# A change to a kernel

A Trainium2 kernel in Tile for eight cores. Each change is traced through the code before it is run; then its result is given, and at the end why.

## The inputs

From the reference program:

~~~python
D_MODEL = 2048
BATCH = 1
SEQ = 256
DEPTH = 2
SB_HEADS = 8
SB_HEAD_DIM = 128
SB_WIDTH = SB_HEADS * SB_HEAD_DIM
QUERY_BLOCK = 128
SSM_WIDTH = D_MODEL // 4
SSM_GROUP = 16
SSM_GROUPS = SSM_WIDTH // SSM_GROUP
SSM_STATE = 64
SCAN_CHUNK = 128
DT_MIN = 1e-3
DT_MAX = 1e-1
MEM_TOKENS = 256
MEM_HEADS = 4
MEM_HEAD_DIM = 128
MEM_WIDTH = MEM_HEADS * MEM_HEAD_DIM
N_BRANCHES = 3
IN_WIDTH = 3 * SB_WIDTH + SSM_WIDTH + MEM_WIDTH + N_BRANCHES * D_MODEL
D_FF = ((8 * D_MODEL + 3 * 256 - 1) // (3 * 256)) * 256
DN_ALPHA = (2 * DEPTH) ** 0.25
DN_BETA = (8 * DEPTH) ** -0.25
LN_EPS = 1e-5
kernel_name = "hybrid_sb_s5_mem_deepnorm"
~~~

The reference program's inputs, by name, type and shape, before any split over the cores:

~~~text
x: bfloat16 [1, 256, 2048]
mem: bfloat16 [1, 256, 2048]
w_in: bfloat16 [2, 2048, 10240]
b_in: bfloat16 [2, 10240]
sb_w_out: bfloat16 [2, 1024, 2048]
ssm_lambda_re: bfloat16 [2, 32, 64]
ssm_lambda_im: bfloat16 [2, 32, 64]
ssm_log_dt: bfloat16 [2, 32]
ssm_b_re: bfloat16 [2, 32, 64, 16]
ssm_b_im: bfloat16 [2, 32, 64, 16]
ssm_c_re: bfloat16 [2, 32, 16, 64]
ssm_c_im: bfloat16 [2, 32, 16, 64]
ssm_d: bfloat16 [2, 512]
ssm_w_glu: bfloat16 [2, 512, 1024]
ssm_w_out: bfloat16 [2, 512, 2048]
mem_w_kv: bfloat16 [2, 2048, 1024]
mem_w_out: bfloat16 [2, 512, 2048]
w_o: bfloat16 [2, 2048, 2048]
ln1_g: bfloat16 [2, 2048]
ln1_b: bfloat16 [2, 2048]
ffn_w_gate_up: bfloat16 [2, 2048, 11264]
ffn_w_down: bfloat16 [2, 5632, 2048]
ln2_g: bfloat16 [2, 2048]
ln2_b: bfloat16 [2, 2048]
~~~

## The kernel

This version passes the check below. Parts that the changes do not touch are left out, as marked.

~~~python
from contextlib import ExitStack
import concourse.bass as bass
import concourse.tile as tile
from concourse import mybir
BF = mybir.dt.bfloat16
F32 = mybir.dt.float32
I32 = mybir.dt.int32
AL = mybir.AluOpType
AF = mybir.ActivationFunctionType
X = mybir.AxisListType.X
ALL = ("core_a", "core_b", "hbm")
GROUPS = [list(range(8))]
D = 2048
ALPHA = 4.0 ** 0.25
EPS = 1e-5
FF = 5632
FFC = 704
TWO_PI = 6.2831845
INV_2PI = 0.15915494309189535
MAGIC = 12582912.0
SCALE = 128.0 ** -0.5
def input_shard_spec():
# ... lines 23 to 38 left out
def kernel(tc, ins, outs):
    nc = tc.nc
    V, S, PE, G, SP = nc.vector, nc.scalar, nc.tensor, nc.gpsimd, nc.sync
# ... lines 42 to 44 left out
    half = pid // 4
    with (
        nc.allow_non_contiguous_dma(reason="small parameter loads"),
        tc.sbuf_pool(name="const", bufs=1) as cp,
        tc.sbuf_pool(name="wts", bufs=1) as wp,
        tc.sbuf_pool(name="act", bufs=1) as ap,
        tc.sbuf_pool(name="tmp", bufs=2) as tp,
        tc.psum_pool(name="acc", bufs=6) as pacc,
        tc.psum_pool(name="ptr", bufs=2) as ptr,
    ):
        ctx = ExitStack()
        EN = mybir.EngineType
        ctx.enter_context(tc.manual_schedule(engines={EN.PE}))
        bulk = []
        DEPTH = 3
        def load1(dst, src):
            i = SP.dma_start(out=dst, in_=src)
            if len(bulk) >= DEPTH:
                tc.add_manual_dep(
                    i.ins, bulk[-DEPTH].ins.name,
                    mybir.DependencyInfo(mybir.DependencyClass.Sync, mybir.DependencyReason.DATA),
                    reason="few loads in flight",
                )
            bulk.append(i)
        def load(dst, src, step=None):
            n = dst.shape[1]
            step = step or n
            for k in range(0, n, step):
                load1(dst[:, k:k + step], src[:, k:k + step])
        def exchange(dst, src, stream, **pattern):
            with tc.collective(replica_groups=GROUPS, shared_outs=[dst], sems=1, stream=stream) as cc:
                inc = cc.remote_dma_broadcast_einops(dst, src, remote_sem=cc.sems[0], **pattern)
                cc.wait_inc(cc.sems[0], inc, acquire=[dst])
        def acc(name="acc"):
            return pacc.tile([128, 512], F32, name=name, tag="acc")
        xnat = ap.tile([128, 4, D], BF, name="xnat", tag="hbuf")
        boot = wp.tile([128, 2, 4096], BF, name="boot", tag="wdn")
# ... lines 82 to 84 left out
        ident = cp.tile([128, 128], BF, name="ident")
# ... lines 86 to 88 left out
        mth = cp.tile([128, 128], F32, name="mth")
# ... lines 90 to 92 left out
        jvi = cp.tile([128, 42], I32, name="jvi")
        G.iota(jvi[:, 0:9], pattern=[[1, 9]], base=0, channel_multiplier=0)
        G.iota(jvi[:, 9:42], pattern=[[1, 33]], base=-1, channel_multiplier=0)
        jv = cp.tile([128, 42], F32, name="jv")
        V.tensor_copy(jv[:], jvi[:])
        same = cp.tile([128, 8, 16], F32, name="same")
# ... lines 99 to 105 left out
        nhalf = cp.tile([128, 1], F32, name="nhalf")
        V.memset(nhalf[:], -0.5)
        ones = cp.tile([128, 1], F32, name="ones")
        V.memset(ones[:], 1.0)
        W = [dict(), dict()]
        def win(l):
            return ins["w_in"][l].rearrange("(k p) e -> p k e", p=128)
        def load_u(l):
            t = W[l]["u"] = wp.tile([128, 16, 64], BF, name="wu", tag="wu")
            load(t[:], win(l)[:, :, bass.ds(pid * 64 + 3072, 64)])
        def load_qkv(l, which):
            if "qkv" not in W[l]:
                W[l]["qkv"] = wp.tile([128, 3, 16, 128], BF, name="wqkv", tag="wqkv")
            for t in which:
                load(W[l]["qkv"][:, t], win(l)[:, :, bass.ds(pid * 128 + 1024 * t, 128)], 8)
        def load_kv(l):
            t = W[l]["kv"] = wp.tile([128, 16, 128], BF, name="wkv", tag="wkv")
            load(t[:], ins["mem_w_kv"][l].rearrange("(p k) e -> p k e", k=16))
        def load_qm(l):
            t = W[l]["qm"] = wp.tile([128, 16, 128], BF, name="wqm", tag="wqm")
            load(t[:], win(l)[:, :, bass.ds(head * 128 + 3584, 128)], 8)
        def load_gate(l, b):
            t = W[l][f"g{b}"] = wp.tile([128, 16, 256], BF, name=f"wg{b}", tag=f"wg{b}")
            load(t[:], win(l)[:, :, bass.ds(pid * 256 + 4096 + 2048 * b, 256)], 4)
        def load_small(l):
            w = W[l]
            blk = ap.tile([128, 40, 256], BF, name="wsmall", tag="hbuf")
            w["glu"] = blk[0:64, 0:8, :]
            glu = ins["ssm_w_glu"][l].rearrange("(r p) e -> p r e", p=64)
            load(blk[0:64, 0:8, 0:128], glu[:, :, bass.ds(head * 128, 128)])
            load(blk[0:64, 0:8, 128:256], glu[:, :, bass.ds(head * 128 + 512, 128)])
            w["sb"] = blk[:, 8:16, :]
            load(w["sb"], ins["sb_w_out"][l].rearrange("(k p) e -> p k e", p=128), 4)
            w["mem"] = blk[:, 20:24, :]
            load(w["mem"], ins["mem_w_out"][l].rearrange("(k p) e -> p k e", p=128))
            w["ssm"] = blk[:, 16:20, :]
            load(w["ssm"], ins["ssm_w_out"][l].rearrange("(k p) e -> p k e", p=128))
            w["o"] = blk[:, 24:40, :].rearrange("p (j n) e -> p j (n e)", j=2)
            for j in range(2):
                for n in range(0, D, 1024):
                    load1(w["o"][:, j, n:n + 1024], ins["w_o"][l][j * 128:j * 128 + 128, n:n + 1024])
        def load_gu(l, blocks):
            src = ins["ffn_w_gate_up"][l].rearrange("(k p) e -> p k e", p=128)
            for b in blocks:
                if b < 2:
                    for i, n in enumerate(("gate", "up")):
                        t = W[l][f"{n}{b}"] = wp.tile([128, 16, 256], BF, name=f"w{n}{b}", tag=("wga", "wg")[b] + str(i))
                        load(t[:], src[:, :, bass.ds(pid * FFC + FF * i + 256 * b, 256)], 4)
                else:
                    t = W[l]["gu2"] = wp.tile([128, 16, 384], BF, name="wgu2", tag="wqkv")
                    for i in range(2):
                        load(t[:, :, 192 * i:192 * i + 192], src[:, :, bass.ds(pid * FFC + FF * i + 512, 192)], 4)
        def load_down(l):
            t = W[l]["down"] = wp.tile([128, 6, D], BF, name="wdown", tag="wdn")
            src = ins["ffn_w_down"][l]
            for i in range(5):
                for n in range(0, D, 1024):
                    load1(t[:, i, n:n + 1024], src[i * 128:i * 128 + 128, n:n + 1024])
            load1(t[0:64, 5, :], src[640:704, :])
        P = [dict(), dict()]
        srow = cp.tile([4, 2 * 128 + 2], BF, name="srow")
        brow = boot[0:4, 1, :].rearrange("p (i c) -> p i c", i=2)
        cn = cp.tile([64, 2, 2, 2, 64], BF, name="cn")
        prow = cp.tile([18, 256], BF, name="prow")
        col = cp.tile([128, 2, 18], F32, name="col")
        lnp = cp.tile([128, 4, 2, 256], BF, name="lnp")
        LN = ("ln1_g", "ln2_g", "ln1_b", "ln2_b")
        def load_ssm_params():
            for i, n in enumerate(("ssm_lambda_re", "ssm_lambda_im")):
                SP.dma_start(out=srow[:, i * 128:i * 128 + 128], in_=ins[n].rearrange("l (q g) p -> (l q) (g p)", q=2))
            SP.dma_start(out=srow[:, 256:258], in_=ins["ssm_log_dt"].rearrange("l (q g) -> (l q) g", q=2))
            for i, n in enumerate(("ssm_b_re", "ssm_b_im")):
                SP.dma_start(out=brow[:, i], in_=ins[n].rearrange("l (q g) p c -> (l q) (g p c)", q=2))
            for i, n in enumerate(("ssm_c_re", "ssm_c_im")):
                SP.dma_start(out=cn[:, i, :, 0, :], in_=ins[n].rearrange("l g c p -> (g c) l p"))
        def load_params():
            b_in = ins["b_in"]
            G.memset(prow[:], 0.0)
            row = lambda r, n: prow[2 * r:2 * r + 2, 0:n]
            G.dma_start(out=row(0, 64), in_=b_in[:, bass.ds(pid * 64 + 3072, 64)])
            G.dma_start(out=row(2, 128), in_=b_in[:, bass.ds(pid * 128 + 1024, 128)])
            G.dma_start(out=row(1, 128), in_=b_in[:, bass.ds(pid * 128, 128)])
            for b in range(3):
                G.dma_start(out=row(4 + b, 256), in_=b_in[:, bass.ds(pid * 256 + 4096 + 2048 * b, 256)])
            G.dma_start(out=row(3, 128), in_=b_in[:, bass.ds(head * 128 + 3584, 128)])
            G.dma_start(out=row(7, 64), in_=ins["ssm_d"][:, :])
            G.dma_start(out=row(8, 128), in_=b_in[:, bass.ds(pid * 128 + 2048, 128)])
        def load_ln():
            for i, n in enumerate(LN):
                for l in range(2):
                    src = ins[n][l].rearrange("(c f) -> c f", c=8).unsqueeze(1).to_broadcast([8, 16, 256])
                    G.dma_start(out=lnp[:, i, l, :], in_=src)
        def prep_params():
            t = ptr.tile([128, 1024], BF, name="prt", tag="tr")
            for j in range(2):
                PE.transpose(t[:, j * 18:j * 18 + 18], prow[:, j * 128:j * 128 + 128], ident[0:18, 0:18])
            V.tensor_copy(col[:].rearrange("p j r -> p (j r)"), t[:, 0:36])
            V.tensor_scalar(col[:, :, 8:14], col[:, :, 8:14], 0.5, None, AL.mult)
            c = lambda r, l, j=0, n=128: col[0:n, j, 2 * r + l:2 * r + l + 1]
            for l in range(2):
                P[l].update(b_u=c(0, l, n=64), b_q=c(1, l), b_k=c(2, l), b_qm=c(3, l), d=c(7, l, n=64), b_v=c(8, l),
                            b_g=[[c(4 + b, l, j) for j in range(2)] for b in range(3)])
        def prep_ln():
            G.tensor_scalar(lnp[:, 0:2], lnp[:, 0:2], 0.5, None, AL.mult)
            for l in range(2):
                for i, n in enumerate(LN):
                    P[l][n] = lnp[:, i, l]
        pw = cp.tile([128, 3, 4, 9], F32, name="pw")
        cs = cp.tile([128, 2, 4, 42], F32, name="cs")
        sinS = cp.tile([128, 2, 4, 33], F32, name="sinS")
        bb = cp.tile([128, 2, 4, 16], F32, name="bb")
        mg = cp.tile([128, 4, 9], F32, name="mg")
        shared = {"pf": "mt2", "wr": "mt1", "turns": "mt0", "tag": "me", "tbg": "gl_th", "tav": "gl_y", "tbv": "gl_y2",
                  "bd": "mt1"}
        f = lambda nm, shape, dt=F32: tp.tile(shape, dt, name=f"sp_{nm}", tag=shared.get(nm, f"sp_{nm}"), bufs=1)
        def prep_scalars():
# ... lines 222 to 224 left out
            t = ptr.tile([128, 1024], BF, name="srt", tag="tr")
            rows = [srow[:, 0:128], srow[:, 128:256], drow[:].rearrange("r g p -> r (g p)"), srow[:, 0:128]]
            rows += [brow[:, i, c::16] for i in range(2) for c in range(16)]
            for n, s in enumerate(rows):
                PE.transpose(t[:, 4 * n:4 * n + 4], s, ident[0:4, 0:4])
            pf = f("pf", [128, 4, 36])
            V.tensor_copy(pf[:].rearrange("p r n -> p n r"), t[:, 0:144].rearrange("p (n r) -> p n r", r=4))
            lre, lim = pf[:, :, 0:1], pf[:, :, 1:2]
            bre, bim = pf[:, :, 4:20], pf[:, :, 20:36]
            dt = f("dt", [128, 4, 1])
            S.activation(dt[:], pf[:, :, 2:3], AF.Exp)
            ar, tr, t8 = f("ar", [128, 4, 1]), f("tr", [128, 4, 1]), f("t8", [128, 4, 1])
            V.tensor_mul(tr[:], lim, dt[:])
            V.tensor_mul(ar[:], lre, dt[:])
            V.tensor_scalar(tr[:], tr[:], INV_2PI, None, AL.mult)
            def wrap(x):
                n = tp.tile([128, 4, 42], F32, name="sp_wr", tag="mt1", bufs=1)
                n = n[:, :, 0:x.shape[2]]
                V.tensor_scalar(n, x, MAGIC, None, AL.add)
                V.tensor_scalar(n, n, MAGIC, None, AL.subtract)
                V.tensor_sub(x, x, n)
# ... lines 246 to 289 left out
        def prep_tables(l):
            p = P[l]
            L = slice(2 * l, 2 * l + 2)
            p["cos"], p["sinS"] = cs[:, 0, L, 9:42], sinS[:, :, L, :]
            decay = cp.tile([128, 2, 2, 17], F32, name="decay", tag="s_decay")
# ... lines 295 to 298 left out
            sw = tp.tile([128, 2, 2, 8, 64], BF, name="sw", tag="part", bufs=1)
# ... lines 300 to 302 left out
            ck = cp.tile([128, 2, 2, 9, 64], BF, name="ck", tag="s_ck")
            G.memset(ck[:], 0.0)
            def cplx(E, nm, dst, n, xr, xi, ar_, ai_, op):
                ta, tb = f("ta" + nm, [128, 2, 9, 16]), f("tb" + nm, [128, 2, 9, 16])
                E.tensor_tensor(ta[:, :, 0:n], xr, ar_, AL.mult)
                E.tensor_tensor(tb[:, :, 0:n], xi, ai_, AL.mult)
                for g in range(2):
                    for q in range(2):
                        c0 = (2 * q + g) * 16
                        E.tensor_tensor(dst[g * 64:g * 64 + 64, q, :, c0:c0 + 16],
                                        ta[g * 64:g * 64 + 64, q, 0:n], tb[g * 64:g * 64 + 64, q, 0:n], op)
# ... lines 314 to 319 left out
            for r in range(2):
                ct = ptr.tile([128, 1024], BF, name="ct", tag="tr")
# ... lines 322 to 337 left out
            wt = cp.tile([128, 16, 128], BF, name="wt", tag="s_wt")
            for hh in range(2):
                tps = ptr.tile([128, 1024], BF, name="wtp", tag="tr")
# ... lines 341 to 354 left out
            kp = cp.tile([128, 4, 64], BF, name="kp", tag="s_kp")
# ... lines 356 to 359 left out
        def XT(xT, k):
            return xT[:, :, (k % 2) * 8 + k // 2, :]
        def transpose_x(h):
            xT = ap.tile([128, 8, 16, 16], BF, name=f"xT{h}", tag=f"xT{h}", bufs=2)
            for j, copy in enumerate((V.tensor_copy, S.copy)):
                t = ptr.tile([128, 1024], BF, name="xt", tag="tr")
                for c in range(8):
                    k = 2 * c + j
                    PE.transpose(t[:, c * 128:(c + 1) * 128], xnat[:, h, k * 128:(k + 1) * 128], ident[:])
                copy(xT[:, :, j * 8:j * 8 + 8, :].rearrange("p r c t -> p c r t"),
                     t[:].rearrange("p (c r t) -> p c r t", c=8, r=8))
            return xT
        def transpose_mem(h):
            for b, copy in enumerate((V.tensor_copy, S.copy)):
                t = ptr.tile([128, 1024], BF, name="xt", tag="tr")
                for i in range(8):
                    PE.transpose(t[:, i * 128:(i + 1) * 128], xnat[:, 2 + h, b * 8 + i::16], ident[:])
                copy(memT[:, b * 8:b * 8 + 8, h * 128:(h + 1) * 128], t[:].rearrange("p (a c) -> p a c", a=8))
        xa = [None, None]
        class MemKV:
            def __init__(s, l):
                s.l = l
            def mm(s):
                ps = acc("kvps")
                for k in range(16):
                    PE.matmul(ps[:, 0:256], W[s.l]["kv"][:, k, :], memT[:, k, :], start=k == 0, stop=k == 15)
                mine = ap.tile([128, 256], BF, name="kvm", tag="kvm")
                S.copy(mine[:], ps[:, 0:256])
                s.every = ap.tile([128, 8, 256], BF, name="kva", tag="sg1")
                exchange(s.every[:], mine[:], "kv", repeat="R p f -> S p R f")
            def sel(s):
                l = s.l
                sel = ap.tile([128, 2, 256], BF, name="kvs", tag="kvs")
                V.tensor_copy(sel[:, 0:1, :], s.every[:, bass.ds(head, 1), :])
                V.tensor_copy(sel[:, 1:2, :], s.every[:, bass.ds(head + 4, 1), :])
                km = cp.tile([128, 256], BF, name=f"km{l}")
                G.tensor_copy(km[:], sel[:, 0, :])
                vm = cp.tile([128, 2, 128], BF, name=f"vm{l}")
                t = ptr.tile([128, 1024], BF, name="vmt", tag="tr")
                for b in range(2):
                    PE.transpose(t[:, b * 128:(b + 1) * 128], sel[:, 1, b * 128:(b + 1) * 128], ident[:])
                S.copy(vm[:].rearrange("p a b -> p (a b)"), t[:, 0:256])
                P[l]["km"], P[l]["vm"] = km, vm
        class Layer:
            def __init__(s, l):
                s.l, s.w, s.p = l, W[l], P[l]
                s.kT = ap.tile([128, 256], BF, name="kT", tag="kT")
                s.vn = ap.tile([128, 2, 128], BF, name="vn", tag="vn")
                s.last = None
        class Mix:
            def __init__(s, L, h, xT):
                s.L, s.l, s.h, s.xT, s.p, s.w = L, L.l, h, xT, L.p, L.w
                s.out = ap.tile([128, 256], BF, name="mixo", tag=f"mixo{h}")
                s.gt = ap.tile([128, 3, 2, 128], BF, name="gt", tag=f"gt{h}")
            def t(s, nm, shape, dt=F32):
                return tp.tile(shape, dt, name=nm, tag=nm, bufs=1)
            def th(s, nm, shape, dt=F32):
                return tp.tile(shape, dt, name=nm, tag=f"{nm}{s.h}", bufs=1)
            def u(s):
                s.u2 = u2 = tp.tile([128, 128], BF, name="u2", tag=f"u2{s.h}", bufs=1)
                ups = acc("ups")
                for k in range(16):
                    PE.matmul(ups[0:64, 0:128], s.w["u"][:, k, :], XT(s.xT, k), start=k == 0, stop=k == 15)
                S.activation(u2[0:64, :], ups[0:64, 0:128], AF.Identity, bias=s.p["b_u"])
                S.activation(u2[64:128, 1:128], ups[0:64, 0:127], AF.Identity, bias=s.p["b_u"])
                V.memset(u2[64:128, 0:128:8], 0.0)
            def sps(s):
                u2, p, h = s.u2, s.p, s.h
                sps = acc("sps")
                for q in range(2):
                    for r in range(2):
                        for kk in range(4):
                            c0 = (r * 2 + q) * 16
                            PE.matmul(sps[:, c0:c0 + 16], p["wt"][:, (q * 2 + r) * 4 + kk, :], u2[:, 7 - 2 * kk::8],
                                      start=kk == 0, stop=kk == 3)
                rot = lambda a, i: a[:, :, 16 * h + i:16 * h + i + 16]
                cosb = lambda i: rot(p["cos"], i).unsqueeze(1).to_broadcast([128, 2, 2, 16])
                sin = lambda r, i: rot(p["sinS"][:, r], i)
                m1, m2 = s.t("ss_m1", [128, 2, 2, 17]), s.t("ss_m2", [128, 2, 2, 16])
                sx = s.t("ss_sx", [128, 2, 2, 16])
                gt = tp.tile([128, 2, 2, 17], F32, name="ss_g", tag="ss_g", bufs=2)
                S.copy(sx[:].rearrange("n r q j -> n (r q j)"), sps[:, 0:64])
                if h == 0:
                    V.memset(m1[:, :, :, 0:1], 0.0)
                else:
                    V.tensor_copy(m1[:, :, :, 0:1], s.L.last[:, :, :, 16:17])
                V.tensor_tensor(m1[:, :, :, 1:17], sx[:], cosb(1), AL.mult)
                for r in range(2):
                    V.tensor_mul(m2[:, r], sx[:, 1 - r], sin(r, 1))
                V.tensor_add(m1[:, :, :, 1:17], m1[:, :, :, 1:17], m2[:])
                fl = lambda t: t[:].rearrange("n r q j -> n (r q j)")
                V.tensor_tensor_scan(fl(gt), fl(p["decay"]), fl(m1), 0.0, AL.mult, AL.add)
                s.L.last = gt
                V.tensor_tensor(sx[:], gt[:, :, :, 0:16], cosb(0), AL.mult)
                for r in range(2):
                    V.tensor_mul(m2[:, r], gt[:, 1 - r, :, 0:16], sin(r, 0))
                s.hp = s.t("ss_hp", [128, 2, 2, 16], BF)
                V.tensor_sub(s.hp[:], sx[:], m2[:])
            def yps(s):
                u2, p, hp = s.u2, s.p, s.hp
                yps = acc("yps")
                yv = yps[0:64, 0:128].rearrange("n (j t) -> n j t", t=8)
                uv = u2[:].rearrange("n (j t) -> n j t", t=8)
                for kk in range(4):
                    k = 2 * kk
                    PE.matmul(yv[:, :, k:8], p["kp"][:, kk, :], uv[:, :, 0:8 - k], start=kk == 0, stop=False)
                for t in range(8):
                    for q in range(2):
                        for r in range(2):
                            PE.matmul(yv[:, :, t], p["ck"][:, q, r, t + 1, :], hp[:, r, q, :], start=False,
                                      stop=t == 7 and q == 1 and r == 1)
                y, y2, th = (s.t(f"gl_{n}", [64, 128]) for n in ("y", "y2", "th"))
                V.scalar_tensor_tensor(y[:], u2[0:64, :], p["d"], yps[0:64, 0:128], AL.mult, AL.add)
                V.tensor_mul(y2[:], y[:], y[:])
                V.tensor_scalar(y2[:], y2[:], 0.044715, 1.0, AL.mult, AL.add)
                V.tensor_mul(y2[:], y2[:], y[:])
                S.activation(th[:], y2[:], AF.Tanh, scale=0.7978845608028654)
                gm = ap.tile([64, 128], BF, name="gm", tag=f"gm{s.h}")
                V.scalar_tensor_tensor(gm[:], th[:], 1.0, y[:], AL.add, AL.mult)
                s.ga = ap.tile([64, 8, 128], BF, name="ga", tag=f"ga{s.h}")
                exchange(s.ga[:], gm[:], f"g{s.h}", repeat="R p f -> S p R f")
            def glu(s):
                w = s.w["glu"]
                gs = s.t("gs", [64, 8, 64], BF)
                V.tensor_copy(gs[:], s.ga[:, :, bass.ds(half * 64, 64)])
                pa, pb = acc("gpa"), acc("gpb")
                for dst, c0 in ((pb, 128), (pa, 0)):
                    for r in range(8):
                        PE.matmul(dst[:, 0:64], w[:, r, c0:c0 + 128], gs[:, r, :], start=r == 0, stop=r == 7)
                th = s.t("gth", [128, 64])
                S.activation(th[:], pb[:, 0:64], AF.Tanh, scale=0.25)
                V.scalar_tensor_tensor(s.out[:, 192:256], th[:], 1.0, pa[:, 0:64], AL.add, AL.mult)
            def send(s):
                s.all = ap.tile([128, 8, 256], BF, name="sg", tag=f"sg{s.h}")
                exchange(s.all[:], s.out[:], f"s{s.h}", repeat="R p f -> S p R f")
            def proj(s, t):
                ps = acc("qk")
                for k in range(16):
                    PE.matmul(ps[:, 0:128], s.w["qkv"][:, t, k, :], XT(s.xT, k), start=k == 0, stop=k == 15)
                return ps[:, 0:128]
            def k(s):
                S.activation(s.L.kT[:, s.h * 128:(s.h + 1) * 128], s.proj(1), AF.Identity, bias=s.p["b_k"])
            def q(s):
                s.qT = s.th("qT", [128, 128], BF)
                S.activation(s.qT[:], s.proj(0), AF.Identity, bias=s.p["b_q"])
            def v(s):
                s.vT = s.th("vT", [128, 128], BF)
                S.activation(s.vT[:], s.proj(2), AF.Identity, bias=s.p["b_v"])
            def vt(s):
                t = ptr.tile([128, 1024], BF, name="vt", tag="tr")
                PE.transpose(t[:, 0:128], s.vT[:], ident[:])
                S.copy(s.L.vn[:, s.h, :], t[:, 0:128])
            def z(s):
                n = 128 * (s.h + 1)
                zp = acc("zp")
                PE.matmul(zp[:, 0:n], s.qT[:], s.L.kT[:, 0:n], start=True, stop=True)
                a, pt = s.th("ath", [128, 256]), s.th("apt", [128, 258])
                S.activation(a[:, 0:n], zp[:, 0:n], AF.Tanh, scale=0.5 * SCALE)
                V.tensor_tensor(a[:, n - 128:n], a[:, n - 128:n], mth[:], AL.min)
                V.tensor_scalar(a[:, 0:n], a[:, 0:n], -0.5, 0.5, AL.mult, AL.add)
                V.memset(pt[:, n:n + 1], 1.0)
                V.tensor_tensor_scan(pt[:, 0:n][:, ::-1], a[:, 0:n][:, ::-1], ones[:].to_broadcast([128, n]), 1.0,
                                     AL.mult, AL.mult)
                s.wb = tp.tile([128, 256], BF, name="awb", tag=f"awb{s.h}", bufs=1)
                V.tensor_sub(s.wb[:, 0:n], pt[:, 1:n + 1], pt[:, 0:n])
            def awt(s):
                n = 128 * (s.h + 1)
                t = ptr.tile([128, 1024], BF, name="awt", tag="tr")
                for b in range(s.h + 1):
                    PE.transpose(t[:, b * 128:(b + 1) * 128], s.wb[:, b * 128:(b + 1) * 128], ident[:])
                s.wT = tp.tile([128, 256], BF, name="awT", tag=f"awT{s.h}", bufs=1)
                S.copy(s.wT[:, 0:n], t[:, 0:n])
            def sbp(s):
                ps = acc("sbp")
                for b in range(s.h + 1):
                    PE.matmul(ps[:, 0:128], s.L.vn[:, b, :], s.wT[:, b * 128:(b + 1) * 128], start=b == 0, stop=b == s.h)
                V.tensor_copy(s.out[:, 0:128], ps[:, 0:128])
            def xs(s):
                s.xsel = s.t("xs", [128, 4, 16, 16], BF)
                V.tensor_copy(s.xsel[:], s.xT[:, bass.ds(half * 4, 4), :, :])
            def qm(s):
                ps = acc("qmp")
                for k in range(16):
                    PE.matmul(ps[:, 0:64], s.w["qm"][:, k, :], XT(s.xsel, k), start=k == 0, stop=k == 15)
                s.qmT = s.th("qm", [128, 64], BF)
                S.activation(s.qmT[:], ps[:, 0:64], AF.Identity, bias=s.p["b_qm"])
            def smp(s):
                sp = acc("smp")
                PE.matmul(sp[0:64, 0:256], s.qmT[:], s.p["km"][:], start=True, stop=True)
                mx = tp.tile([64, 4], F32, name="mx", tag="mx")
                V.reduce_max(mx[:, 0:1], sp[0:64, 0:256], axis=X)
                V.tensor_scalar(mx[:, 1:2], mx[:, 0:1], -SCALE, None, AL.mult)
                e = s.t("me", [64, 256])
                S.activation(e[:], sp[0:64, 0:256], AF.Exp, bias=mx[:, 1:2], scale=SCALE, accum_out=mx[:, 2:3])
                V.reciprocal(mx[:, 3:4], mx[:, 2:3])
                s.pb = s.th("mpb", [64, 256], BF)
                V.tensor_scalar(s.pb[:], e[:], mx[:, 3:4], None, AL.mult)
            def mpt(s):
                t = ptr.tile([128, 1024], BF, name="mpt", tag="tr")
                for b in range(2):
                    PE.transpose(t[:, b * 64:(b + 1) * 64], s.pb[:, b * 128:(b + 1) * 128], ident[0:64, 0:64])
                s.pT = s.th("mpT", [128, 2, 64], BF)
                S.copy(s.pT[:].rearrange("p b t -> p (b t)"), t[:, 0:128])
            def mmp(s):
                ps = acc("mmp")
                for b in range(2):
                    PE.matmul(ps[:, 0:64], s.p["vm"][:, b, :], s.pT[:, b, :], start=b == 0, stop=b == 1)
                V.tensor_copy(s.out[:, 128:192], ps[:, 0:64])
            def g(s, b):
                ps = acc("gps")
                for j in range(2):
                    for k in range(16):
                        PE.matmul(ps[:, j * 128:(j + 1) * 128], s.w[f"g{b}"][:, k, j * 128:(j + 1) * 128], XT(s.xT, k),
                                  start=k == 0, stop=k == 15)
                for j in range(2):
                    S.activation(s.gt[:, b, j, :], ps[:, j * 128:(j + 1) * 128], AF.Tanh, scale=0.5, bias=s.p["b_g"][b][j])
            def br(s):
                w, all_ = s.w, s.all
                ps = [acc(f"br{b}") for b in range(3)]
                for b, wt, kn, rhs in (
                    (0, w["sb"], 8, lambda k: all_[:, k, 0:128]),
                    (2, w["mem"], 4, lambda k: all_[:, k::4, 128:192]),
                    (1, w["ssm"], 4, lambda k: all_[:, k::4, 192:256]),
                ):
                    for j in range(2):
                        for k in range(kn):
                            PE.matmul(ps[b][:, j * 128:(j + 1) * 128], wt[:, k, j * 128:(j + 1) * 128], rhs(k),
                                      start=k == 0, stop=k == kn - 1)
                m = [s.t(f"mt{b}", [128, 256]) for b in range(3)]
                gv = lambda b: s.gt[:, b].rearrange("p j t -> p (j t)")
                for b in (0, 2, 1):
                    V.scalar_tensor_tensor(m[b][:], gv(b), 1.0, ps[b][:, 0:256], AL.add, AL.mult)
                    if b == 2:
                        V.tensor_add(m[0][:], m[0][:], m[2][:])
                s.mm = ap.tile([128, 2, 128], BF, name="mrg", tag=f"mrg{s.h}")
                V.scalar_tensor_tensor(s.mm[:].rearrange("p j t -> p (j t)"), m[1][:], 0.25, m[0][:], AL.mult, AL.add)
            def wo(s):
                return Norm(s.L, 1, s.h).sums(lambda n: [(s.mm[:, j, :], s.w["o"][:, j, n]) for j in range(2)])
        class Norm:
            def __init__(s, L, which, h):
                s.L, s.l, s.n, s.h, s.p = L, L.l, which, h, L.p
            def sums(s, terms):
                part = tp.tile([128, D], BF, name="part", tag="part", bufs=1)
                for n in range(4):
                    c = slice(n * 512, n * 512 + 512)
                    ps = acc("pp")
                    t = terms(c)
                    for i, (a, b) in enumerate(t):
                        PE.matmul(ps[:], a, b, start=i == 0, stop=i == len(t) - 1)
                    (S.copy, V.tensor_copy)[n % 2](part[:, c], ps[:])
                s.recv = ap.tile([128, 8, 256], BF, name="recv", tag="recv")
                exchange(s.recv[:], part[:], f"p{s.h}", rearrange="R (S t) (c f) -> S (c t) R f", sizes={"c": 8})
                return s
            def reduce(s):
                h = s.h
                y = s.y = tp.tile([128, 256], F32, name="ly", tag=f"ly{h}", bufs=1)
                z = s.z = tp.tile([128, 256], F32, name="lz", tag=f"lz{h}", bufs=1)
                st = s.st = tp.tile([128, 2], F32, name="lst", tag=f"lst{h}", bufs=1)
                V.tensor_reduce(z[:], s.recv[:].rearrange("p r f -> p f r"), axis=X, op=AL.add)
                V.scalar_tensor_tensor(y[:], xa[h][:], 2.0 * ALPHA, z[:], AL.mult, AL.add, accum_out=st[:, 0:1])
                S.activation(z[:], y[:], AF.Square, accum_out=st[:, 1:2])
            def stats(s):
                h, st = s.h, s.st
                ps = acc("lps")
                PE.matmul(ps[:, 0:2], same[:].rearrange("p c t -> p (c t)"), st[:], start=True, stop=True)
                m = s.m = tp.tile([128, 8], F32, name="lm", tag=f"lm{h}", bufs=1)
                V.tensor_copy(m[:, 0:2], ps[:, 0:2])
                V.scalar_tensor_tensor(m[:, 2:3], m[:, 0:1], m[:, 0:1], m[:, 1:2], AL.mult, AL.subtract)
                V.tensor_scalar(m[:, 3:4], m[:, 2:3], -0.25, EPS, AL.mult, AL.add)
                G.tensor_tensor(m[:, 4:5], m[:, 3:4], nhalf[:], AL.pow)
            def apply(s):
                m, h, z = s.m, s.h, s.z
                V.tensor_scalar(z[:], s.y[:], m[:, 0:1], m[:, 4:5], AL.subtract, AL.mult)
                V.tensor_mul(z[:], z[:], s.p[f"ln{s.n}_g"])
                xo = ap.tile([128, 256], BF, name="lxo", tag="lxo")
                V.tensor_add(xo[:], z[:], s.p[f"ln{s.n}_b"])
                return xo
            def spread(s):
                xo, h = s.apply(), s.h
                t = ptr.tile([128, 1024], BF, name="lt", tag="tr")
                for j in range(2):
                    PE.transpose(t[:, j * 128:(j + 1) * 128], xo[:, j * 128:(j + 1) * 128], ident[:])
                xs = ap.tile([128, 256], BF, name="lxs", tag="lxs")
                V.tensor_copy(xs[:], t[:, 0:256])
                xT = ap.tile([128, 8, 16, 16], BF, name=f"xT{h}", tag=f"xT{h}", bufs=2)
                exchange(xT[:].rearrange("p r k t -> p r (k t)"), xs[:], f"x{h}", repeat="R p f -> S p R f")
                na = ap.tile([128, 256], F32, name="xa", tag=f"xa{h}", bufs=1)
                G.tensor_tensor(na[:], s.z[:], s.p[f"ln{s.n}_b"], AL.add)
                xa[h] = na
                return xT
            def final(s):
                xo, h = s.apply(), s.h
                xf = ap.tile([128, 8, 256], BF, name=f"xf{h}", tag=f"xT{h}", bufs=2)
                exchange(xf[:], xo[:], f"x{h}", repeat="R p f -> S p R f")
                rows = out[h * 128:(h + 1) * 128, :].rearrange("(r t) (c f) -> c t r f", t=16, c=8)
                for c in range(8):
                    SP.dma_start(out=rows[c], in_=xf[c * 16:c * 16 + 16])
        class Ffn:
            def __init__(s, L, h, xT):
                s.L, s.l, s.w, s.h, s.xT = L, L.l, L.w, h, xT
                s.hm = ap.tile([128, 6, 128], BF, name="hm", tag="hm")
            def mm(s, ps, c, w, col):
                for k in range(16):
                    PE.matmul(ps[:, c:c + 128], w[:, k, col:col + 128], XT(s.xT, k), start=k == 0, stop=k == 15)
            def act(s, dst, pg, pu):
                p, n = pg.shape
                th = tp.tile([128, 256], F32, name="fth", tag="fth")
                S.activation(th[0:p, 0:n], pg, AF.Tanh, scale=0.5)
                V.scalar_tensor_tensor(th[0:p, 0:n], th[0:p, 0:n], 1.0, pg, AL.add, AL.mult)
                V.tensor_mul(dst, th[0:p, 0:n], pu)
            def gate(s, b):
                s.pg = acc("fg")
                for i in range(2):
                    s.mm(s.pg, i * 128, s.w[f"gate{b}"], i * 128)
            def up(s, b):
                pu = acc("fu")
                for i in range(2):
                    s.mm(pu, i * 128, s.w[f"up{b}"], i * 128)
                s.act(s.hm[:, 2 * b:2 * b + 2, :].rearrange("p a b -> p (a b)"), s.pg[:, 0:256], pu[:, 0:256])
            def tail(s):
                w = s.w["gu2"]
                px, pyz = acc("fx"), acc("fyz")
                s.mm(px, 0, w, 0)
                s.mm(pyz, 0, w, 128)
                s.mm(pyz, 128, w, 256)
                u4 = tp.tile([128, 128], F32, name="fu4", tag="fu4", bufs=1)
                u5 = tp.tile([64, 128], F32, name="fu5", tag="fu5", bufs=1)
                S.copy(u4[0:64, :], pyz[64:128, 0:128])
                S.copy(u4[64:128, :], pyz[0:64, 128:256])
                S.copy(u5[:], pyz[64:128, 128:256])
                s.act(s.hm[:, 4, :], px[:, 0:128], u4[:])
                s.act(s.hm[0:64, 5, :], pyz[0:64, 0:128], u5[:])
            def down(s):
                n = [128] * 5 + [64]
                return Norm(s.L, 2, s.h).sums(
                    lambda c: [(s.hm[0:n[i], i, :], s.w["down"][0:n[i], i, c]) for i in range(6)])
        load_ssm_params()
        load_params()
        load_u(0)
        load_gate(0, 0)
        load_qkv(0, (1, 0))
        for h in range(2):
# ... lines 702 to 704 left out
        load_qkv(0, (2,))
        load_qm(0)
        load_gate(0, 1)
        load_gate(0, 2)
        xT = [transpose_x(h) for h in range(2)]
        prep_scalars()
        pt = prep_tables(0)
        next(pt)
        prep_params()
        for h in range(2):
            xa[h] = ap.tile([128, 256], BF, name="xr", tag=f"xa{h}")
            src = ins["x"][0, bass.ds(pid * 16 + 128 * h, 16), :].rearrange("t (c f) -> c t f", c=8)
            for c in range(8):
                G.dma_start(out=xa[h][c * 16:c * 16 + 16], in_=src[c])
        load_ln()
        prep_ln()
        L = Layer(0)
        a, b = [Mix(L, h, xT[h]) for h in range(2)]
        a.u()
        b.u()
        a.g(0)
        b.g(0)
        a.k()
        b.k()
        a.q()
        a.z()
        b.q()
        b.z()
        for _ in pt:
            pass
        transpose_mem(0)
        transpose_mem(1)
        load_small(0)
        a.sps()
        b.sps()
        kv = MemKV(0)
        kv.mm()
        load_kv(1)
        load_gu(0, (0,))
        a.v()
        b.v()
        a.awt()
        a.vt()
        b.vt()
        b.awt()
        a.yps()
        a.xs()
        b.xs()
        a.qm()
        a.sbp()
        b.qm()
        b.sbp()
        b.yps()
        kv.sel()
        a.g(1)
        a.smp()
        b.smp()
        b.g(1)
        load_gu(0, (1, 2))
        a.mpt()
        b.mpt()
        a.g(2)
        a.mmp()
        b.mmp()
        a.glu()
        a.send()
        b.g(2)
        b.glu()
        b.send()
        load_u(1)
        load_qm(1)
        load_gate(1, 2)
        kv = MemKV(1)
        kv.mm()
        load_down(0)
        a.br()
        n0 = a.wo()
        b.br()
        n0.reduce()
        kv.sel()
        n1 = b.wo()
        for l in range(2):
            if l == 0:
                load_small(1)
            if l == 0:
                n0.stats()
            x0 = n0.spread()
            n1.reduce()
            A = Ffn(L, 0, x0)
            A.gate(0)
            n1.stats()
            A.up(0)
            A.gate(1)
            x1 = n1.spread()
            A.up(1)
            A.tail()
            n0 = A.down()
            B = Ffn(L, 1, x1)
            if l == 0:
                pt = prep_tables(1)
                next(pt)
            B.tail()
            if l == 0:
                load_qkv(1, (1, 0, 2))
                next(pt)
            B.gate(1)
            B.up(1)
            if l == 0:
                load_gate(1, 0)
                load_gate(1, 1)
                for _ in pt:
                    pass
            n0.reduce()
            n0.stats()
            B.gate(0)
            if l == 0:
                xT0 = n0.spread()
            else:
                n0.final()
            B.up(0)
            if l == 0:
                load_gu(1, (0,))
            n1 = B.down()
            if l == 1:
                n1.reduce()
                n1.stats()
                n1.final()
                break
            load_down(1)
            L = Layer(1)
            a = Mix(L, 0, xT0)
            a.u()
            a.k()
            a.q()
            a.z()
            a.v()
            a.sps()
            a.xs()
            a.g(2)
            a.vt()
            a.awt()
            a.qm()
            n1.reduce()
            a.sbp()
            a.smp()
            n1.stats()
            a.yps()
            a.g(0)
            a.mpt()
            a.mmp()
            b = Mix(L, 1, n1.spread())
            a.g(1)
            b.u()
            b.k()
            b.q()
            a.glu()
            a.send()
            b.z()
            b.v()
            b.sps()
            b.xs()
            load_gu(1, (2,))
            b.g(2)
            b.vt()
            b.awt()
            b.qm()
            b.sbp()
            b.smp()
            a.br()
            n0 = a.wo()
            b.yps()
            b.g(0)
            b.mpt()
            b.mmp()
            n0.reduce()
            b.g(1)
            load_gu(1, (1,))
            b.glu()
            b.send()
            n0.stats()
            b.br()
            n1 = b.wo()
        ctx.close()
~~~

## The check

Each version is built for the chip and then run in the instruction-level simulator with its race detector on. The run must end, and the outputs must be finite and agree with the reference within bounds. A version can fail by a data race, a semaphore race, a deadlock, NaN or inf, wrong values, a read of memory that it has not written, or a refusal by the build. The simulator fills memory that was never written with NaN and refuses most reads of bytes that still belong to an earlier tile. Tile gives a tile its slot at its first write; tiles of one tag take their slots in the order in which the code first writes them, while other ready work may be reordered; a deadlock over slots is found when the kernel is built.

## Change 1, to the kernel above

~~~diff
--- before.py
+++ after.py
@@ -54,7 +54,7 @@
     ):
         ctx = ExitStack()
         EN = mybir.EngineType
-        ctx.enter_context(tc.manual_schedule(engines={EN.PE}))
+        ctx.enter_context(tc.manual_schedule(engines={EN.PE, EN.DVE, EN.Activation}))
         bulk = []
         DEPTH = 3
         def load1(dst, src):
@@ -215,7 +215,7 @@
         sinS = cp.tile([128, 2, 4, 33], F32, name="sinS")
         bb = cp.tile([128, 2, 4, 16], F32, name="bb")
         mg = cp.tile([128, 4, 9], F32, name="mg")
-        shared = {"pf": "mt2", "wr": "mt1", "turns": "mt0", "tag": "me", "tbg": "gl_th", "tav": "gl_y", "tbv": "gl_y2",
+        shared = {"pf": "mt2", "wr": "mt1", "turns": "mt0", "tag": "me0", "tbg": "me1", "tav": "apt0", "tbv": "apt1",
                   "bd": "mt1"}
         f = lambda nm, shape, dt=F32: tp.tile(shape, dt, name=f"sp_{nm}", tag=shared.get(nm, f"sp_{nm}"), bufs=1)
         def prep_scalars():
@@ -383,9 +383,9 @@
                 ps = acc("kvps")
                 for k in range(16):
                     PE.matmul(ps[:, 0:256], W[s.l]["kv"][:, k, :], memT[:, k, :], start=k == 0, stop=k == 15)
-                mine = ap.tile([128, 256], BF, name="kvm", tag="kvm")
+                mine = ap.tile([128, 256], BF, name="kvm", tag="lxo")
                 S.copy(mine[:], ps[:, 0:256])
-                s.every = ap.tile([128, 8, 256], BF, name="kva", tag="sg1")
+                s.every = ap.tile([128, 8, 256], BF, name="kva", tag="recv")
                 exchange(s.every[:], mine[:], "kv", repeat="R p f -> S p R f")
             def sel(s):
                 l = s.l
@@ -453,7 +453,7 @@
                 V.tensor_tensor(sx[:], gt[:, :, :, 0:16], cosb(0), AL.mult)
                 for r in range(2):
                     V.tensor_mul(m2[:, r], gt[:, 1 - r, :, 0:16], sin(r, 0))
-                s.hp = s.t("ss_hp", [128, 2, 2, 16], BF)
+                s.hp = s.th("ss_hp", [128, 2, 2, 16], BF)
                 V.tensor_sub(s.hp[:], sx[:], m2[:])
             def yps(s):
                 u2, p, hp = s.u2, s.p, s.hp
@@ -468,12 +468,16 @@
                         for r in range(2):
                             PE.matmul(yv[:, :, t], p["ck"][:, q, r, t + 1, :], hp[:, r, q, :], start=False,
                                       stop=t == 7 and q == 1 and r == 1)
-                y, y2, th = (s.t(f"gl_{n}", [64, 128]) for n in ("y", "y2", "th"))
+                y, th = (s.th(f"gl_{n}", [64, 128]) for n in ("y", "th"))
+                y2 = s.t("gl_y2", [64, 128])
                 V.scalar_tensor_tensor(y[:], u2[0:64, :], p["d"], yps[0:64, 0:128], AL.mult, AL.add)
                 V.tensor_mul(y2[:], y[:], y[:])
                 V.tensor_scalar(y2[:], y2[:], 0.044715, 1.0, AL.mult, AL.add)
                 V.tensor_mul(y2[:], y2[:], y[:])
                 S.activation(th[:], y2[:], AF.Tanh, scale=0.7978845608028654)
+                s.y, s.gth = y, th
+            def gelu(s):
+                y, th = s.y, s.gth
                 gm = ap.tile([64, 128], BF, name="gm", tag=f"gm{s.h}")
                 V.scalar_tensor_tensor(gm[:], th[:], 1.0, y[:], AL.add, AL.mult)
                 s.ga = ap.tile([64, 8, 128], BF, name="ga", tag=f"ga{s.h}")
@@ -509,12 +513,15 @@
                 t = ptr.tile([128, 1024], BF, name="vt", tag="tr")
                 PE.transpose(t[:, 0:128], s.vT[:], ident[:])
                 S.copy(s.L.vn[:, s.h, :], t[:, 0:128])
-            def z(s):
+            def zmm(s):
                 n = 128 * (s.h + 1)
                 zp = acc("zp")
                 PE.matmul(zp[:, 0:n], s.qT[:], s.L.kT[:, 0:n], start=True, stop=True)
-                a, pt = s.th("ath", [128, 256]), s.th("apt", [128, 258])
+                s.a = a = s.th("ath", [128, 256])
                 S.activation(a[:, 0:n], zp[:, 0:n], AF.Tanh, scale=0.5 * SCALE)
+            def zd(s):
+                n = 128 * (s.h + 1)
+                a, pt = s.a, s.th("apt", [128, 258])
                 V.tensor_tensor(a[:, n - 128:n], a[:, n - 128:n], mth[:], AL.min)
                 V.tensor_scalar(a[:, 0:n], a[:, 0:n], -0.5, 0.5, AL.mult, AL.add)
                 V.memset(pt[:, n:n + 1], 1.0)
@@ -546,11 +553,13 @@
             def smp(s):
                 sp = acc("smp")
                 PE.matmul(sp[0:64, 0:256], s.qmT[:], s.p["km"][:], start=True, stop=True)
-                mx = tp.tile([64, 4], F32, name="mx", tag="mx")
+                s.mx = mx = tp.tile([64, 4], F32, name="mx", tag="mx")
                 V.reduce_max(mx[:, 0:1], sp[0:64, 0:256], axis=X)
                 V.tensor_scalar(mx[:, 1:2], mx[:, 0:1], -SCALE, None, AL.mult)
-                e = s.t("me", [64, 256])
+                s.e = e = s.th("me", [64, 256])
                 S.activation(e[:], sp[0:64, 0:256], AF.Exp, bias=mx[:, 1:2], scale=SCALE, accum_out=mx[:, 2:3])
+            def soft(s):
+                mx, e = s.mx, s.e
                 V.reciprocal(mx[:, 3:4], mx[:, 2:3])
                 s.pb = s.th("mpb", [64, 256], BF)
                 V.tensor_scalar(s.pb[:], e[:], mx[:, 3:4], None, AL.mult)
@@ -598,6 +607,8 @@
         class Norm:
             def __init__(s, L, which, h):
                 s.L, s.l, s.n, s.h, s.p = L, L.l, which, h, L.p
+                s.xo = None
+                s.scatter = L.l == 0 or which == 1
             def sums(s, terms):
                 part = tp.tile([128, D], BF, name="part", tag="part", bufs=1)
                 for n in range(4):
@@ -607,16 +618,29 @@
                     for i, (a, b) in enumerate(t):
                         PE.matmul(ps[:], a, b, start=i == 0, stop=i == len(t) - 1)
                     (S.copy, V.tensor_copy)[n % 2](part[:, c], ps[:])
-                s.recv = ap.tile([128, 8, 256], BF, name="recv", tag="recv")
-                exchange(s.recv[:], part[:], f"p{s.h}", rearrange="R (S t) (c f) -> S (c t) R f", sizes={"c": 8})
+                if s.scatter:
+                    s.recv = ap.tile([128, 256], BF, name="rsum", tag="rsum")
+                    dst, src = s.recv[:], part[:]
+                    with tc.collective(replica_groups=GROUPS, shared_outs=[dst], shared_ins=[src], sems=1,
+                                       stream=f"p{s.h}") as cc:
+                        inc = cc.remote_dma_broadcast_einops(
+                            dst, src, remote_sem=cc.sems[0], reduce="R (S t) (c f) -> S (c t) f", op=AL.add, sizes={"c": 8})
+                        cc.wait_inc(cc.sems[0], inc, acquire=[dst], acquire_for_writing=[src])
+                else:
+                    s.recv = ap.tile([128, 8, 256], BF, name="recv", tag="recv")
+                    exchange(s.recv[:], part[:], f"p{s.h}", rearrange="R (S t) (c f) -> S (c t) R f", sizes={"c": 8})
                 return s
             def reduce(s):
                 h = s.h
                 y = s.y = tp.tile([128, 256], F32, name="ly", tag=f"ly{h}", bufs=1)
                 z = s.z = tp.tile([128, 256], F32, name="lz", tag=f"lz{h}", bufs=1)
                 st = s.st = tp.tile([128, 2], F32, name="lst", tag=f"lst{h}", bufs=1)
-                V.tensor_reduce(z[:], s.recv[:].rearrange("p r f -> p f r"), axis=X, op=AL.add)
-                V.scalar_tensor_tensor(y[:], xa[h][:], 2.0 * ALPHA, z[:], AL.mult, AL.add, accum_out=st[:, 0:1])
+                total = s.recv
+                if not s.scatter:
+                    total = acc("tot")
+                    for r in range(8):
+                        PE.matmul(total[:, 0:256], ident[:], s.recv[:, r, :], start=r == 0, stop=r == 7)
+                V.scalar_tensor_tensor(y[:], xa[h][:], 2.0 * ALPHA, total[:, 0:256], AL.mult, AL.add, accum_out=st[:, 0:1])
                 S.activation(z[:], y[:], AF.Square, accum_out=st[:, 1:2])
             def stats(s):
                 h, st = s.h, s.st
@@ -629,10 +653,13 @@
                 G.tensor_tensor(m[:, 4:5], m[:, 3:4], nhalf[:], AL.pow)
             def apply(s):
                 m, h, z = s.m, s.h, s.z
+                if s.xo is not None:
+                    return s.xo
                 V.tensor_scalar(z[:], s.y[:], m[:, 0:1], m[:, 4:5], AL.subtract, AL.mult)
                 V.tensor_mul(z[:], z[:], s.p[f"ln{s.n}_g"])
                 xo = ap.tile([128, 256], BF, name="lxo", tag="lxo")
                 V.tensor_add(xo[:], z[:], s.p[f"ln{s.n}_b"])
+                s.xo = xo
                 return xo
             def spread(s):
                 xo, h = s.apply(), s.h
@@ -710,7 +737,6 @@
         prep_scalars()
         pt = prep_tables(0)
         next(pt)
-        prep_params()
         for h in range(2):
             xa[h] = ap.tile([128, 256], BF, name="xr", tag=f"xa{h}")
             src = ins["x"][0, bass.ds(pid * 16 + 128 * h, 16), :].rearrange("t (c f) -> c t f", c=8)
@@ -720,84 +746,93 @@
         prep_ln()
         L = Layer(0)
         a, b = [Mix(L, h, xT[h]) for h in range(2)]
+        prep_params()
         a.u()
         b.u()
         a.g(0)
         b.g(0)
+        next(pt)
         a.k()
         b.k()
+        next(pt)
         a.q()
-        a.z()
+        a.zmm()
         b.q()
-        b.z()
+        b.zmm()
         for _ in pt:
             pass
+        a.sps()
         transpose_mem(0)
+        b.sps()
+        a.zd()
         transpose_mem(1)
         load_small(0)
-        a.sps()
-        b.sps()
         kv = MemKV(0)
         kv.mm()
         load_kv(1)
         load_gu(0, (0,))
-        a.v()
-        b.v()
-        a.awt()
-        a.vt()
-        b.vt()
-        b.awt()
+        b.zd()
         a.yps()
         a.xs()
+        a.v()
+        a.vt()
         b.xs()
+        b.yps()
+        a.gelu()
+        b.v()
+        b.vt()
+        a.awt()
+        b.gelu()
         a.qm()
+        b.qm()
+        b.awt()
         a.sbp()
-        b.qm()
         b.sbp()
-        b.yps()
+        a.g(1)
         kv.sel()
-        a.g(1)
         a.smp()
         b.smp()
         b.g(1)
         load_gu(0, (1, 2))
+        a.soft()
         a.mpt()
-        b.mpt()
+        b.soft()
         a.g(2)
         a.mmp()
+        b.mpt()
         b.mmp()
         a.glu()
         a.send()
-        b.g(2)
         b.glu()
         b.send()
-        load_u(1)
-        load_qm(1)
-        load_gate(1, 2)
         kv = MemKV(1)
         kv.mm()
         load_down(0)
+        load_u(1)
+        load_qm(1)
         a.br()
         n0 = a.wo()
+        b.g(2)
+        load_gate(1, 2)
+        kv.sel()
         b.br()
         n0.reduce()
-        kv.sel()
+        n0.stats()
+        n0.apply()
         n1 = b.wo()
         for l in range(2):
             if l == 0:
                 load_small(1)
-            if l == 0:
-                n0.stats()
             x0 = n0.spread()
-            n1.reduce()
             A = Ffn(L, 0, x0)
             A.gate(0)
-            n1.stats()
             A.up(0)
             A.gate(1)
+            n1.reduce()
+            A.up(1)
+            n1.stats()
+            A.tail()
             x1 = n1.spread()
-            A.up(1)
-            A.tail()
             n0 = A.down()
             B = Ffn(L, 1, x1)
             if l == 0:
@@ -808,14 +843,13 @@
                 load_qkv(1, (1, 0, 2))
                 next(pt)
             B.gate(1)
+            n0.reduce()
             B.up(1)
+            n0.stats()
             if l == 0:
                 load_gate(1, 0)
                 load_gate(1, 1)
-                for _ in pt:
-                    pass
-            n0.reduce()
-            n0.stats()
+            n0.apply()
             B.gate(0)
             if l == 0:
                 xT0 = n0.spread()
@@ -824,6 +858,8 @@
             B.up(0)
             if l == 0:
                 load_gu(1, (0,))
+                for _ in pt:
+                    pass
             n1 = B.down()
             if l == 1:
                 n1.reduce()
@@ -833,55 +869,63 @@
             load_down(1)
             L = Layer(1)
             a = Mix(L, 0, xT0)
+            a.xs()
             a.u()
             a.k()
             a.q()
-            a.z()
+            a.sps()
+            a.zmm()
             a.v()
-            a.sps()
-            a.xs()
-            a.g(2)
-            a.vt()
-            a.awt()
             a.qm()
             n1.reduce()
+            a.zd()
+            a.g(2)
+            a.yps()
+            n1.stats()
+            a.smp()
+            a.vt()
+            a.g(0)
+            a.gelu()
+            a.soft()
+            n1.apply()
+            a.awt()
+            b = Mix(L, 1, n1.spread())
             a.sbp()
-            a.smp()
-            n1.stats()
-            a.yps()
-            a.g(0)
             a.mpt()
             a.mmp()
-            b = Mix(L, 1, n1.spread())
             a.g(1)
+            a.glu()
+            a.send()
+            b.xs()
             b.u()
             b.k()
             b.q()
-            a.glu()
-            a.send()
-            b.z()
+            b.sps()
+            a.br()
+            b.zmm()
             b.v()
-            b.sps()
-            b.xs()
+            b.zd()
+            b.yps()
+            b.qm()
+            n0 = a.wo()
+            b.gelu()
+            b.smp()
+            b.vt()
             load_gu(1, (2,))
             b.g(2)
-            b.vt()
+            b.soft()
             b.awt()
-            b.qm()
             b.sbp()
-            b.smp()
-            a.br()
-            n0 = a.wo()
-            b.yps()
-            b.g(0)
             b.mpt()
             b.mmp()
+            b.glu()
+            b.send()
+            b.g(0)
             n0.reduce()
+            n0.stats()
             b.g(1)
             load_gu(1, (1,))
-            b.glu()
-            b.send()
-            n0.stats()
+            n0.apply()
             b.br()
             n1 = b.wo()
         ctx.close()
~~~

### Trace

**Step 1. The diff, hunk by hunk.**
- `manual_schedule` now covers PE, DVE and Activation, so their instructions keep the order of the code.
- `shared` sends scratch `tag`, `tbg`, `tav`, `tbv` to tags `me0`, `me1`, `apt0`, `apt1`.
- `MemKV.mm`: `kvm` moves to tag `lxo`, `kva` to tag `recv`.
- `sps`: `ss_hp` becomes per half.
- `yps` splits into `yps` and `gelu`; `gl_y` and `gl_th` become per half, `gl_y2` stays shared.
- `z` splits into `zmm` and `zd`, `smp` into `smp` and `soft`; `me` becomes per half.
- `Norm`: a reducing exchange into `rsum` `[128, 256]` for layer 0 and for `which == 1`; otherwise `recv` is summed by PE into an `acc` tile.
- `apply` caches `xo`.
- The drivers of both layers are reordered, with three `next(pt)` calls in layer 0.

**Step 2. What does the first hunk take away?** Before, only PE had to follow the code; a DVE instruction waiting for a slot could be passed by other ready DVE work. With `engines={EN.PE, EN.DVE, EN.Activation}` a blocked instruction blocks everything behind it on its engine. Each `bufs=1` tag therefore needs a test: is a new tile of that tag first written, in code order, before the last use of the previous one?

**Step 3. Split tiles: per-half tags.**
- `gl_y0` and `gl_th0` are written in `a.yps` and last read in `a.gelu`. `b.yps` lies between them but uses `gl_y1` and `gl_th1`. `gl_y2` is consumed by the `S.activation(th[:], y2[:], ...)` inside the same `yps`. Closed.
- `me0` and `me1` are separate across `a.smp`, `b.smp`, `a.soft`, `b.soft`. `mx` uses the pool's `bufs=2`, and two are live. Closed.
- `ss_hp0` is written in `a.sps` and read in `a.yps`, while `b.sps` writes `ss_hp1`. Closed by `s.th("ss_hp", ...)`.
- `ath{h}` lives from `zmm` to `zd`, and both halves have their own. Closed.

**Step 4. Scratch of the tables.** `ta` and `tb` are `[128, 2, 9, 16]` F32, 1152 bytes per partition, against 1032 for `apt` and 1024 for `me`; a tag takes the maximum. In layer 0 `zd` and `smp` come after `for _ in pt`. In layer 1 the tables finish before `B.down()`, ahead of that layer's `a.zd` and `a.smp`. No overlap in code order. The third `next(pt)` depends on yields in the omitted lines of `prep_tables`, so it stays undecided.

**Step 5. Tags `lxo`, `recv`, `rsum`.** `MemKV(0)` writes `recv`, and its `sel` reads it before `MemKV(1)` writes it again. `MemKV(1).sel` runs before any layer-1 FFN norm uses `recv`. `kvm` of layer 1 is sent before `n0.apply` writes `lxo`. `n0` of `a.wo` is reduced before `b.wo` writes the next `rsum`; then `n1.reduce` precedes `A.down`, and `n0.reduce` precedes `B.down`. All in order.

**Step 6. Tag `xs`, which the diff does not touch.** `xs` has
`s.xsel = s.t("xs", [128, 4, 16, 16], BF)`
and `t` is `tp.tile(shape, dt, name=nm, tag=nm, bufs=1)`. Both halves therefore share one slot. The write is `V.tensor_copy(s.xsel[:], ...)` on DVE; the last read is in `qm`, `PE.matmul(ps[:, 0:64], s.w["qm"][:, k, :], XT(s.xsel, k), ...)` for k = 0 to 15.

The new layer-0 order is `a.yps, a.xs, a.v, a.vt, b.xs, b.yps, a.gelu, b.v, b.vt, a.awt, b.gelu, a.qm, b.qm`. Can `b.xs` obtain the slot? It is held by a's tile until the 16 matmuls of `a.qm`, seven calls later. Does PE reach `a.qm` while DVE waits?

**Step 7. Following the three queues by hand from `b.xs`.**
- DVE: `b.xs` copy (waits for `a.qm` on PE), then the `b.yps` ops `scalar_tensor_tensor` into `y` and the three ops on `y2`, then `a.gelu` and the rest.
- Activation: after `a.vt`'s `S.copy` comes `S.activation(th[:], y2[:], AF.Tanh, ...)` of `b.yps`, which needs `y2` from DVE; then `b.v`'s `S.activation(s.vT[:], s.proj(2), ...)`.
- PE: `b.yps` matmuls (inputs `u2`, `kp`, `ck`, `hp` are ready), the `b.v` projection into another of the six `acc` slots, then `b.vt`'s `PE.transpose(t[:, 0:128], s.vT[:], ident[:])`, then `a.awt`'s transpose, then `a.qm`.

PE gets through `b.yps` and the `b.v` projection, then stops at `b.vt`, since `vT1` is not written. `vT1` waits on Activation behind the tanh of `b.yps`. That tanh waits for `y2` on DVE. `y2` is behind the `b.xs` copy, which waits for `a.qm`, which is behind `b.vt` on PE. The circle is closed:
`b.xs` (DVE) → `a.qm` (PE) → `b.vt` (PE) → `b.v` (Activation) → `b.yps` tanh (Activation) → `b.yps` `y2` (DVE) → `b.xs`.

**Step 8. Does anything break this circle?** Could b's tile have another slot? The pool's `bufs=2` is overridden by the `bufs=1` in `t`. Could `b.xs` be passed? `V` is `nc.vector`, now a manual engine, and its `b.yps` ops stay behind it. Could the tanh be passed? `S` is manual too. Could PE take `a.qm` first? PE was already manual, and the Trainium skill's TensorE page lets only LDWEIGHTS be pulled ahead, while matmuls start and complete in program order. A second chain gives the same result: `a.awt`'s transposes need `wb0`, which `a.zd` already delivered before, so they add no escape.

The old driver had `a.xs, b.xs, a.qm` as well. There DVE could issue other ready work while `b.xs` waited, so PE could reach `a.qm`. The first hunk removed that freedom, and the new order puts `b.yps` and `b.vt` inside the gap.

**Step 9. Layer 1 and the remaining places.** In layer 1 `a.xs` and `a.qm` both precede `b.xs`, so this tag is safe there. The PE sum in `reduce` is legal: bf16 `ident` and `s.recv[:, r, :]` go into an F32 PSUM tile with `start=r == 0`, and the DVE then takes one PSUM input. `rsum` holds the sum over the cores in bf16; no printed line shows a refusal of that. The new collective arguments cannot be judged from the printed lines.

**Step 10. Weighing.** The circle on tag `xs` follows from printed lines alone and holds on every schedule, because all three engines involved are pinned to code order. Slots are assigned when the kernel is built, so it should show up there, before any value is computed. The number of yields in `prep_tables` and the builder's view of the reducing exchange could stop the trace earlier, but nothing printed says so. The forecast is a deadlock over the single `xs` slot in layer 0, between the copy of `b.xs` and the matmuls of `a.qm`.

Verdict before the run: it deadlocks (chance of passing: 4 in 100).

### Result

The version deadlocked.

~~~text
concourse.bass_interp.DeadlockException: Deadlock detected!
Tile xs_948 (needed by I-949, InstTensorCopy from kernel.py::546) is waiting for a slot of tag 'xs' (without tag= or offset=, a tile's tag is its name) of pool 'tmp' (bufs=1); all of that tag's slots are held by xs_924.
Tile kva_1336 (needed by I-1337, InstRemoteDMABroadcastHostgenTriggerAnt from kernel.py::75) is waiting for a slot of tag 'recv' of pool 'act' (bufs=1); all of that tag's slots are held by kva_854.
Tile wup1_1186 (needed by I-1187, InstDMACopy from kernel.py::61) is waiting for a slot of tag 'wg1' of pool 'wts' (bufs=1); all of that tag's slots are held by wg1_239.
If the tiles on a line above must be live at the same time, raise bufs= for their tag or give some of them another tag.
Core 0, ins I-990, InstTensorScalarPtr from kernel.py::473 deadlocked waiting for instruction I-949, InstTensorCopy from kernel.py::546 to start in instruction I-990
Core 0, ins I-991, InstTensorTensor from kernel.py::474 deadlocked waiting for instruction I-990, InstTensorScalarPtr from kernel.py::473 to complete in instruction I-991
Core 0, ins I-992, InstTensorScalarPtr from kernel.py::475 deadlocked waiting for instruction I-991, InstTensorTensor from kernel.py::474 to complete in instruction I-992
Core 0, ins I-993, InstTensorTensor from kernel.py::476 deadlocked waiting for instruction I-992, InstTensorScalarPtr from kernel.py::475 to complete in instruction I-993
Core 0, ins I-993, InstTensorTensor from kernel.py::476 deadlocked waiting for instruction I-990, InstTensorScalarPtr from kernel.py::473 to complete in instruction I-993
Core 0, ins I-994, InstActivation from kernel.py::477 deadlocked waiting for instruction I-993, InstTensorTensor from kernel.py::476 to complete in instruction I-994
Core 0, ins I-996, InstTensorScalarPtr from kernel.py::482 deadlocked waiting for instruction I-993, InstTensorTensor from kernel.py::476 to start in instruction I-996
[cut]
~~~

## Trying a fix

Steps 6 to 8 found this: `xs_948` is b's tile, `xs_924` a's, and I-990 to I-994 are `b.yps` operations behind copy I-949. The message is cut. A repair must put `a.qm` before `b.xs`; moving the call needs no second slot.

~~~diff
--- before.py
+++ after.py
@@ -777,5 +777,4 @@
         a.v()
         a.vt()
-        b.xs()
         b.yps()
         a.gelu()
@@ -785,4 +784,5 @@
         b.gelu()
         a.qm()
+        b.xs()
         b.qm()
         b.awt()
~~~

`a.qm` now precedes `b.xs`, so the copy waits only for matmuls earlier in the code, and `b.qm` still follows it. Layer 1 already has that order. The printed live ranges of the other single-slot tags close in code order, `recv` and `wg1` included. No memory is added. What remains is what the deadlock hid: the reducing exchange into `rsum`, its bf16 sums and the semaphore counts. A pass is likely. Chance of passing: 80 in 100.

The patched version passed the check.

The run confirms the move: the patched version, not run on a chip, passes. It cures the fault and gives up only the early position of b's copy. "A repair must put `a.qm` before `b.xs`" is too strong: `a.qm` directly after `b.xs`, as in the old driver, needs nothing queued behind that copy either. "waits only for matmuls earlier in the code" is false: the copy reads `xT` and follows `b.gelu`'s DVE operation. No other printed place needs mending.

## Why change 1 failed

The rule that decides: on engines pinned to code order, a tile's first write may wait for a slot only if the last use of the tile that holds it, with everything that this use waits for, needs nothing queued behind that write. With one slot the copy of `b.xs` broke it: `a.qm` came later, behind `b.vt` on PE, and `b.vt` needed the `b.yps` operations queued behind the copy. The rule comes from the slot rules of the check and from the `bufs=1` in `t`.

Before the change two things protected these lines: DVE and Activation were not pinned, and `a.qm` followed `b.xs` directly, so its matmuls needed nothing queued behind that copy.

On a chip. The build stops while the instructions are being ordered, so no program exists and nothing reaches a chip.

The trace in hindsight. Steps 6 and 7 decided it, with one `xs` slot and the circle through three engines.

Step 8 draws a false "so" in "There DVE could issue other ready work while `b.xs` waited, so PE could reach `a.qm`". In the old driver `a.qm` followed `b.xs` directly and needed nothing behind it, so that adjacency was enough even in strict order. Step 8 is also false in "A second chain gives the same result": `wb0` was ready, so there is one circle.

The recounts agree: 1152, 1032 and 1024 bytes, and seven calls from `b.xs` to `a.qm`. The patched version keeps the third `next(pt)`, the reducing exchange and its arguments, and its pass settles for the check the doubts of steps 4, 9 and 10. Those doubts touched left-out lines or what the builder does.

To carry over. When a change pins more engines to code order and reorders calls, take each `bufs=1` tag and check that the last reader of the old tile, with everything ahead of it on its own engine, needs nothing queued behind the new tile's first write.
